# A change to a kernel

A Trainium2 kernel in raw Bass. Each change is traced through the code before it is run; then its result is given, and at the end why.

## The inputs

From the reference program:

~~~python
D_MODEL = 1024
BATCH = 1
SEQ = 512
DEPTH = 2
GRID_W = 64
CTX_LEN = 256
HEAD_DIM = 64
N_HEADS = D_MODEL // HEAD_DIM
A_HEADS = 3 * N_HEADS // 8
A_KV = 2
B_HEADS = N_HEADS // 4
C_HEADS = N_HEADS - A_HEADS - B_HEADS
C_KV = 2
MIX_WIDTH = N_HEADS * HEAD_DIM
WINDOW = 128
A_BLOCK = 128
NA_KH = 8
NA_KW = 16
NA_QCOLS = 16
NA_SLAB = NA_QCOLS + NA_KW
C_BLOCK = 128
FFN_HIDDEN = ((8 * D_MODEL + 3 * 256 - 1) // (3 * 256)) * 256
ROPE_THETA = 10000.0
EPS = 1e-6
NEG_INF = -1e30
_IN_WIDTHS = (A_HEADS * HEAD_DIM, A_KV * HEAD_DIM, A_KV * HEAD_DIM,
              B_HEADS * HEAD_DIM, B_HEADS * HEAD_DIM, B_HEADS * HEAD_DIM,
              C_HEADS * HEAD_DIM, C_KV * HEAD_DIM, C_KV * HEAD_DIM)
IN_WIDTH = sum(_IN_WIDTHS)
IN_SPLIT_POINTS = tuple(int(v) for v in np.cumsum(_IN_WIDTHS)[:-1])
kernel_name = 'hymba_style_diffusion_hybrid_block'
_drawn_inputs = setup_inputs
def setup_inputs(seed: int = 0) -> dict:
    key = jax.random.key(seed)
    ks = jax.random.split(key, 17)
    f32 = jnp.float32
    def nrm(k, shape, s):
        return jax.random.normal(k, shape, f32) * s
    return {
        'x': nrm(ks[0], (BATCH, SEQ, D_MODEL), 1.0),
        'c': nrm(ks[1], (BATCH, D_MODEL), 1.0),
        'ctx': nrm(ks[2], (BATCH, CTX_LEN, D_MODEL), 1.0),
        'c_ctx': nrm(ks[3], (D_MODEL,), 1.0),
        'w_mod': nrm(ks[4], (DEPTH, D_MODEL, 6 * D_MODEL), 0.5 * D_MODEL ** -0.5),
        'b_mod': nrm(ks[5], (DEPTH, 6 * D_MODEL), 0.01),
        'norm_attn': 1.0 + nrm(ks[6], (DEPTH, D_MODEL), 0.01),
        'norm_ffn': 1.0 + nrm(ks[7], (DEPTH, D_MODEL), 0.01),
        'w_in': nrm(ks[8], (DEPTH, D_MODEL, IN_WIDTH), D_MODEL ** -0.5),
        'qk_norm': 1.0 + nrm(ks[9], (DEPTH, 6, HEAD_DIM), 0.01),
        'sink': nrm(ks[10], (DEPTH, A_HEADS), 0.5),
        'rpb': nrm(ks[11], (DEPTH, B_HEADS, 2 * NA_KH - 1, 2 * NA_KW - 1), 0.1),
        'w_out': nrm(ks[12], (DEPTH, MIX_WIDTH, D_MODEL), MIX_WIDTH ** -0.5),
        'w_gate': nrm(ks[13], (DEPTH, D_MODEL, FFN_HIDDEN), D_MODEL ** -0.5),
        'w_up': nrm(ks[14], (DEPTH, D_MODEL, FFN_HIDDEN), D_MODEL ** -0.5),
        'w_down': nrm(ks[15], (DEPTH, FFN_HIDDEN, D_MODEL), FFN_HIDDEN ** -0.5),
    }
def setup_inputs(seed=0):
    import zlib
    import numpy as np
    out = dict(_drawn_inputs(seed))
    spreads = {}
    factors = {'b_mod': 4.519, 'norm_attn': 8.0, 'norm_ffn': 8.0, 'qk_norm': 8.0, 'sink': 8.0, 'rpb': 8.0}
    for name, (base, spread) in spreads.items():
        noise = np.random.default_rng([zlib.crc32(name.encode()), seed]).standard_normal(out[name].shape)
        drawn = base * np.exp(spread * noise) if base else spread * noise
        out[name] = __import__('jax').numpy.asarray(drawn.astype(out[name].dtype))
    for name, factor in factors.items():
        out[name] = (out[name] * factor).astype(out[name].dtype)
    return out
~~~

## The kernel

This version passes the check below. Parts that the changes do not touch are left out, as marked.

~~~python
from contextlib import ExitStack
import numpy as np
import concourse.bass as bass
from concourse import mybir
F32 = mybir.dt.float32
I32 = mybir.dt.int32
F32R = mybir.dt.float32r
F16 = mybir.dt.float16
BF16 = mybir.dt.bfloat16
ALU = mybir.AluOpType
ACT = mybir.ActivationFunctionType
AX_X = mybir.AxisListType.X
P = 128
D = 1024
KT = D // P
LAT, CTX = 512, 256
TOK = LAT + CTX
DEPTH = 2
GRID_W, ROWS = 64, 8
HD = 64
# ... lines 21 to 23 left out
SCALE = HD ** -0.5
NEG = -1e30
LAG = 3
SHIFT = 14 * float(np.log(2.0))
# ... lines 28 to 33 stand in the diff
UNITS_PER_LAYER = 16 + KT + sum(2 * n + KT for n in CHUNKS)
A0, B0, C0 = 0, 640, 1408
QKV = (
    [("v", 0, None, (A0 + 512, A0 + 576)), ("k", 3, 1, (A0 + 384, A0 + 448))]
# ... lines 38 to 47 left out
QK_UNITS = [j for j, (w, *_) in enumerate(QKV) if w[0] != "v"]
N_LOCAL = sum(w in ("kb", "qb") for w, *_ in QKV)
SLAB = [0, 8, 24, 32]
# ... lines 51 to 55 left out
def attention_steps(layer):
    out = []
    def latent(group, q0, kt, v0, o0):
        for i in range(3):
            for half in range(2):
                for qb in range(4):
                    lo, hi = (max(qb - 1, 0), min(qb + 2, 4)) if group == "A" else (0, 4)
# ... lines 63 to 86 left out
    for h in range(4):
        for cb in range(4):
            v0 = V_AT[2 + h // 2] + 64 * (h % 2)
            out.append(dict(group="B", q=Q_HEAD[4 + h // 2][h % 2], k=K_HEAD[6 + h // 2][h % 2], q0=128 * cb,
                            k0=ROWS * SLAB[cb], local=256,
# ... lines 92 to 109 left out
    before = [p for p in STEPS[:g] if p["layer"] == s["layer"]][-2:]
# ... lines 111 to 142 left out
BANK_AT = {item: i for i, item in enumerate(BANKS)}
def trunk(nc, x, c, ctx, c_ctx, w_mod, b_mod, norm_attn, norm_ffn, w_in, qk_norm, sink, rpb, w_out,
          w_gate, w_up, w_down, k_ident, k_pairs, k_swap, k_cos, k_sin, k_window, k_columns, out):
    inv_dram = nc.dram_tensor("inv_rows", [2, 2, TOK], F32, kind="Internal").ap()
    bias_dram = nc.dram_tensor("bias_rows", [DEPTH * 4 * 15, 16 * 48], F32, kind="Internal").ap()
    with ExitStack() as stack:
        at = [(nc.sbuf_base + 63) // 64 * 64]
        def place(name, shape, dt, where=None):
            size = (2 if dt in (F16, BF16) else 4) * int(np.prod(shape[1:]))
            addr = at[0] if where is None else where
            if where is None:
                at[0] += (size + 63) // 64 * 64
            return nc.alloc_sbuf_tensor_at(name, shape, dt, offset=addr)
        def sem(name):
            return stack.enter_context(nc.semaphore(name))
# ... lines 158 to 161 left out
        ident = place("ident", [P, P], F32)
        pair_ones = place("pair_ones", [P, P], F32)
        swap = place("swap", [P, P], F32)
        ones = place("ones", [P, P], F32)
        cos = place("cos", [P, LAT], F32)
        sin = place("sin", [P, LAT], F32)
        window = place("window", [P, 2, P], BF16)
        columns = place("columns", [P, 3, 32], F32)
        eps = place("eps", [P, 1], F32)
        root_first = place("root_first", [P, 1], F32)
# ... lines 172 to 175 left out
        score_scale = place("score_scale", [P, 3, DEPTH * 3], F32)
        v_max = place("v_max", [P, DEPTH * 4, 2], F32)
        v_scale = place("v_scale", [P, DEPTH * 4, 2], F32)
        turnstile = place("turnstile", [P, 1], F32)
        vecs = place("vecs", [P, P + N_ROWS], F32)
        silu_c = place("silu_c", [P, 2 * KT], F32)
# ... lines 182 to 185 left out
        sinks = place("sinks", [P, DEPTH * 6], F32)
        mod = place("mod", [P, DEPTH, N_MOD, 2], F32)
        gain = place("gain", [P, DEPTH, 2, KT, 2], F32)
        norm_at = at[0]
        sq = [place(f"sq{i}", [P, TOK], F32) for i in range(2)]
        root = place("root", [P, TOK], F32)
# ... lines 192 to 198 stand in the diff
        stat = place("stat", [P, 4, 96], F32, a0 + 30912)
        wide = place("wide", [P, 4, ROWS, 48], F32, a0 + 32448)
        o_sum = [place(f"o_sum{i}", [P, 4, HD], F32, a0 + 38592 + i * 1024) for i in range(2)]
        mod_row = [place(f"mod_row{i}", [4, P], F32, a0 + 40640 + i * 512) for i in range(2)]
        b0 = at[0]
        v = place("v", [P, 64 * 128], F16)
        ks = place("ks", [P, 8, 2, TOK], F16)
# ... lines 206 to 211 stand in the diff
        tokens = place("tokens", [P, 6, D], F32, b0)
        raw_q = [place(f"raw_q{i}", [P, TOK], F32, (c0, c0 + 3072, b0 + 40960)[i]) for i in range(3)]
        q_n = [place(f"q_n{i}", [P, LAT], F32, c0 + 6144 + i * 2048) for i in range(2)]
# ... lines 215 to 218 left out
        mod_rows = place("mod_rows", [2, MOD_FIRST * P], F32, c0 + 2048)
        mod_chunk = place("mod_chunk", [P, 8, 2 * P], F32, b0 + 49152)
        mod_acc = place("mod_acc", [P, 2, 2 * P], F32, b0 + 57344)
        silu_g = [place(f"silu_g{i}", [P, TOK], F32, c0 + i * 3072) for i in range(2)]
        prod = [place(f"prod{i}", [P, TOK], F32, c0 + 6144 + i * 3072) for i in range(2)]
        zeros = place("zeros", [P, 1, 64], F32, c0)
# ... lines 225 to 228 left out
        acc = [stack.enter_context(nc.psum_tensor(f"acc{i}", [P, 1024], F32)) for i in range(2)]
        side = stack.enter_context(nc.psum_tensor("side", [P, 1024], F32))
        small = stack.enter_context(nc.psum_tensor("small", [P, 512], F32))
        mod_ps = stack.enter_context(nc.psum_tensor("mod_ps", [P, 512], F32))
        inv_b = [inv, root]
        turned_at = [side[:, 0:512], side[:, 512:1024], mod_ps[:, :]]
# ... lines 235 to 241 stand in the diff
        inv_out = [sem(f"inv_out{i}") for i in range(2)]
        inv_in = [sem(f"inv_in{i}") for i in range(2)]
        mod_start_done, mod_rows_ready, mod_first = sem("mod_start_done"), sem("mod_rows_ready"), sem("mod_first")
        mod_chunk_in, mod_step, mod_sum, mod_late = sem("mod_chunk_in"), sem("mod_step"), sem("mod_sum"), sem("mod_late")
        vecs_in = sem("vecs_in")
        wide_in = sem("wide_in")
        out_in = sem("out_in")
        filled, zeros_set, passed = sem("filled"), sem("zeros_set"), sem("passed")
        hi_w, split_ready, unit_done = sem("hi_w"), sem("split_ready"), sem("unit_done")
        vec_ps, vec_ready, silu_c_ready = sem("vec_ps"), sem("vec_ready"), sem("silu_c_ready")
        masks_ready, sinks_ready = sem("masks_ready"), sem("sinks_ready")
        scale_step, rows_ready, scale_ps, scale_ready = sem("scale_step"), sem("rows_ready"), sem("scale_ps"), sem("scale_ready")
        t_ready, t_hi, t_lo = sem("t_ready"), sem("t_hi"), sem("t_lo")
        stack_in = [sem(f"stack_in{i}") for i in range(2)]
        v_step, v_scaled = sem("v_step"), sem("v_scaled")
        mod_ready, gain_ready = sem("mod_ready"), sem("gain_ready")
        xt_ps, xt_act, xt_dve = sem("xt_ps"), sem("xt_act"), sem("xt_dve")
        sq_ready, ssq_part, root_ready, inv_ready = sem("sq_ready"), sem("ssq_part"), sem("root_ready"), sem("inv_ready")
        inv_spread = sem("inv_spread")
        scaled_ready, h_hi, h_lo = sem("scaled_ready"), sem("h_hi"), sem("h_lo")
        qkv_copied, q_sq, q_ssq, q_root, q_inv = sem("qkv_copied"), sem("q_sq"), sem("q_ssq"), sem("q_root"), sem("q_inv")
        q_normed, q_swapped, q_cos_ready, q_sin_ready, q_ready = (
            sem("q_normed"), sem("q_swapped"), sem("q_cos_ready"), sem("q_sin_ready"), sem("q_ready"))
# ... lines 265 to 276 left out
        def u_in(l):
            return l * (UNITS_PER_LAYER + len(ATTN_MOD))
        def u_mod(n):
            return 16 + n
        def u_out(l):
            return u_in(l) + 16 + (len(ATTN_MOD) if l == 0 else 0)
# ... lines 283 to 286 left out
        def width(l):
            return TOK if l < DEPTH - 1 else LAT
# ... lines 289 to 298 left out
        def by_col(ap):
            return ap.rearrange("p (c r) -> p r c", r=ROWS)
        @block.sync
# ... lines 302 to 314 stand in the diff
                sp.wait_ge(split_ready, u - 1)
                sp.dma_start(raw_w[u % 2][:, :, :], w_mod[ll, :, P * m:P * m + P].rearrange("(k p) n -> p k n", p=P)
                             ).then_inc(raw_in[u % 2], 16)
            def inv_to_dram(l, j):
# ... lines 319 to 322 left out
                sp.wait_ge(q_row, i + 1)
                if i >= 2:
                    sp.wait_ge(inv_in[i % 2], 16 * 2 * (i // 2))
                rows = bass.AP(inv_dram.tensor, (i % 2) * 2 * TOK, [[P, 2 * w // P], [1, P]])
                sp.dma_start(rows, inv_row[i % 2][0:2 * w // P, :]).then_inc(inv_out[i % 2], 16)
            def inv_from_dram(l, j):
# ... lines 329 to 332 left out
                sp.wait_ge(inv_out[i % 2], 16 * (i // 2 + 1))
                if i % N_QK < 2:
                    sp.wait_ge(scaled_ready, (2 * l + 1) * KT)
                else:
                    sp.wait_ge(q_normed, i - 1)
                for half in range(2):
                    src = bass.AP(inv_dram.tensor, (i % 2) * 2 * TOK + half * w, [[0, 64], [1, w]])
                    sp.dma_start(inv_b[i % 2][64 * half:64 * half + 64, 0:w], src).then_inc(inv_in[i % 2], 16)
            def stack_up(l, j):
# ... lines 342 to 347 left out
                for half in range(2):
                    own = q_split[i % 2][64 * half:64 * half + 64]
                    for part in range(2):
                        if kind[0] == "q":
                            sp.dma_start(qs[64 * part:64 * part + 64, Q_HEAD[t][half], 0:w], own[:, part, 0:w]
                                         ).then_inc(stack_in[i % 2], 16)
                        else:
                            for row in range(2):
                                sp.dma_start(ks[64 * row:64 * row + 64, K_HEAD[t][half], part, :], own[:, part, :]
                                             ).then_inc(stack_in[i % 2], 16)
            for l in range(DEPTH):
                def load_out(j):
                    u = u_out(l) + j
                    sp.wait_ge(split_ready, u - 1)
                    for half in range(2):
                        rows = raw_w[u % 2][64 * half:64 * half + 64]
                        for k0, n, r0, step in ((0, 3, 192 * half, 64), (3, 2, 384 + 64 * half, 128), (5, 3, 640 + 192 * half, 64)):
                            src = bass.AP(w_out.tensor, (l * D + r0) * D + P * j, [[D, 64], [step * D, n], [1, P]])
                            sp.dma_start(rows[:, k0:k0 + n, :], src).then_inc(raw_in[u % 2], 16)
                for j, (_, _, _, cols) in enumerate(QKV):
                    u = u_in(l) + j
                    if u >= 2:
                        sp.wait_ge(split_ready, u - 1)
                    for half in range(2):
# ... lines 372 to 377 stand in the diff
                stack_up(l, 8)
                inv_to_dram(l, 12)
                stack_up(l, 9)
                inv_from_dram(l, 12)
                if l == 0:
                    load_mod(0)
                    load_mod(1)
                    sp.wait_ge(bias_rows_in, 16)
# ... lines 386 to 401 left out
                def load_bias(h, r):
                    src = bass.AP(bias_dram.tensor, ((l * 4 + h) * 15 + 7 - r) * 768, [[48, 16], [768, ROWS], [1, 48]])
# ... lines 404 to 445 left out
        def _(pool):
# ... lines 447 to 460 left out
            for l in range(DEPTH):
# ... lines 462 to 496 left out
                def take_output(k):
# ... lines 498 to 510 left out
                    else:
                        pool.tensor_tensor(o[:, 4:6, s["o"]:s["o"] + 2 * HD].rearrange("p t (h d) -> p t h d", h=2),
                                           o_sum[gk % 2][:, :, :].rearrange("p (t h) d -> p t h d", h=2),
                                           r.rearrange("p (t h) d -> p t h d", h=2), ALU.mult).then_inc(o_ready, 1)
# ... lines 515 to 526 left out
                for ch, n in enumerate(CHUNKS):
# ... lines 528 to 531 left out
                    with pool.Fori(0, KT // 2) as d:
                        for s in range(2):
                            u = u_down(l, ch) + s
                            split(s, n, d * 16 + (raw_at(l, ("down", ch), None) + 16), d * 2 + (u - 1), d * 2 + (u + 1))
# ... lines 536 to 541 stand in the diff
            pe.wait_ge(ctx_in, 16)
            for k in range(KT):
                if k >= 2:
                    pe.wait_ge(xt_act if k % 2 == 0 else xt_dve, k // 2)
                for t in range(6):
                    mm = pe.transpose(acc[k % 2][:, P * t:P * t + P], tokens[:, t, P * k:P * k + P], ident[:, :])
                mm.then_inc(xt_ps, 1)
            pe.wait_ge(rows_ready, 1)
            pe.transpose(side[:, 0:N_ROWS], rows_s[:, :], ident[0:N_ROWS, 0:N_ROWS]).then_inc(scale_ps, 1)
# ... lines 551 to 561 left out
            def modulation(n):
                free_bank(("m", n))
                ps = turned_at[BANK_AT["m", n] % 3]
                if n:
                    pe.wait_ge(mod_row_ready, n)
                    pe.matmul(ps[:, P:P + 2], mod_row[(n - 1) % 2][:, :], fold[:, :], start=True, stop=True).then_inc(mod_turned, 1)
# ... lines 568 to 572 left out
                pe.wait_ge(split_ready, u + 1)
                for part in range(2):
                    for k in range(KT):
                        mm = pe.matmul(ps[0:4, 0:P], silu4[:, k, :], split_w[u % 2][:, part, k, :],
# ... lines 577 to 590 stand in the diff
                    pe.wait_ge(scale_ready, 1)
                pe.wait_ge(ssq_part, (nu + 1) * N_ADD)
                for t in range(w // P):
                    pe.matmul(side[:, TOK + t:TOK + t + 1], inv[:, P * t:P * t + P], ones[:, 0:1], start=(t == 0), stop=False)
                pe.wait_ge(sq_ready, (nu + 1) * KT)
                for t in range(w // P):
                    mm = pe.matmul(side[:, TOK + t:TOK + t + 1], sq[(KT - 1) % 2][:, P * t:P * t + P], ones[:, 0:1],
                                   start=False, stop=(t == w // P - 1))
                mm.then_inc(ssq_done, 1)
            def spread_inverse(nu, w):
                pe.wait_ge(inv_ready, nu + 1)
                for t in range(w // P):
                    mm = pe.matmul(side[:, P * t:P * t + P], norm_inv[:, t:t + 1].broadcast_to((P, P)), ident[:, :],
                                   start=True, stop=True)
                mm.then_inc(inv_spread, 1)
            def dense_tile(slot, k, n, moving, w):
                for part in (0, 1, 2):
                    for a, b in ((0, 512), (512, TOK))[:1 if w == LAT else 2]:
                        mm = pe.matmul(acc[slot][:, a:b], split_w[slot][:, part == 2, k, :],
                                       moving[:, part == 1, k, a:b],
                                       start=(k == 0 and part == 0), stop=(k == n - 1 and part == 2))
                if k == n - 1:
                    mm.then_inc(unit_done, 1)
# ... lines 614 to 618 left out
            def dense_pair(w, each_k):
                for k in range(KT + LAG):
                    if k < KT:
                        each_k(k)
                        dense_tile(0, k, KT, act, w)
                    if k >= LAG:
                        dense_tile(1, k - LAG, KT, act, w)
            for l in range(DEPTH):
                if l == 0:
                    pe.wait_ge(silu_c_ready, 1)
                    pe.wait_ge(vec_ready, 1)
# ... lines 630 to 642 stand in the diff
                    kind, t, _, _ = QKV[j]
                    slot = (u_in(l) + j) % 2
                    if kind[0] == "v" and v_before(j):
                        pe.wait_ge(v_ready, l * 4 + v_before(j))
                    if kind[0] == "v":
                        pe.wait_ge(qkv_copied, l * 16 + j + 1)
                        src = raw_q[j % 3]
                        if kind == "v":
                            for i in range(6):
                                mm = pe.transpose(side[:, P * i:P * i + P], src[:, P * i:P * i + P], ident[:, :])
                        else:
                            pe.wait_ge(q_row, l * N_QK + qk_before(j))
                            for i in range(8):
                                a = ROWS * SLAB[i // 2] + P * (i % 2)
                                pe.transpose(side[:, P * i:P * i + P], src[:, a:a + P], ident[:, :])
                            for i in range(2):
                                mm = pe.transpose(mod_ps[:, 256 + P * i:256 + P * i + P], src[:, LAT + P * i:LAT + P * i + P], ident[:, :])
                        mm.then_inc(v_ps, 1)
                    else:
                        pe.wait_ge(q_sq, l * N_QK + qk_before(j) + 1)
                        if l == 0 and qk_before(j) == 0:
                            pe.wait_ge(consts_in, N_CONST * 16)
# ... lines 665 to 670 left out
                        for t in range(tiles):
                            c = t
                            mm = pe.matmul(mod_ps[:, c:c + tiles + 1:tiles], sq[slot][:, P * t:P * t + P],
                                           pair_ones[:, 0:P:64], start=True, stop=True)
                        mm.then_inc(q_ssq, 1)
                def turn_inv(j):
# ... lines 677 to 681 left out
                    pe.transpose(mod_ps[0:n, 32:32 + P], inv_tok[i % 2][:, 0:n], ident[:, :]).then_inc(q_turned, 1)
                def after_norm(j):
# ... lines 684 to 689 left out
                    pe.matmul(small[:, 0:LAT], swap[:, :], q_n[i % 2][:, :], start=True, stop=True).then_inc(q_swapped, 1)
                for j in range(16):
                    if j < 16:
                        u = u_in(l) + j
# ... lines 694 to 699 left out
                            pe.wait_ge(xt_act, 4)
                            pe.wait_ge(xt_dve, 4)
                        else:
# ... lines 703 to 709 stand in the diff
                    after_norm(j - 3)
                    after_copy(j - 1)
                def score(g):
# ... lines 713 to 738 left out
                    for at_, k0, size, first in pieces:
# ... lines 740 to 742 left out
                        mm = pe.matmul(out_, q, ks[:, s["k"], 1, k0:k0 + size], start=False, stop=not masks)
                        for b, which in masks:
                            a = at_ + P * (b - first)
                            mm = pe.matmul(acc[g % 2][:, a:a + P], ident16[:, :], window[:, which, :],
                                           start=False, stop=b == masks[-1][0])
                    mm.then_inc(scores, 1)
                def turn(g):
# ... lines 750 to 752 left out
                    for c, (a, b) in enumerate(s["chunks"], c0_):
# ... lines 754 to 756 left out
                        for t in range(a, b, P):
                            mm = pe.transpose(turned_at[BANK_AT["p", c] % 3][:, t - a:t - a + P], prob[g % 3][:, 1 + t:1 + t + P], ident[:, :])
                        mm.then_inc(prob_ps, 1)
                def weigh(g):
# ... lines 761 to 769 left out
                    for t, vc in enumerate(s["v"]):
                        pe.matmul(small[:, at_:at_ + 128], prob_t[g % 4][:, 0, P * t:P * t + P], v[:, 2 * vc:2 * vc + 128],
                                  start=(t == 0), stop=False)
                        mm = pe.matmul(small[:, at_:at_ + HD], prob_t[g % 4][:, 1, P * t:P * t + P], v[:, 2 * vc:2 * vc + HD],
# ... lines 774 to 792 left out
                def outputs_to_features(m):
                    if m >= 2:
                        pe.wait_ge(ot_lo, l * KT + m - 1)
                    for t in range(n_t):
                        mm = pe.transpose((side, acc[1])[m % 2][:, P * t:P * t + P], o[:, t, P * m:P * m + P], ident[:, :])
# ... lines 798 to 813 left out
                for ch, n in enumerate(CHUNKS):
                    f0 = sum(CHUNKS[:ch])
                    pe.wait_ge(resid, 32 * l + KT * (ch + 1) - 1)
                    def late_modulation():
                        for a in range(2):
                            for b in range(2):
                                mm = pe.matmul(small[:, 2 * a + b:2 * a + b + 1], mod_acc[:, b, P * a:P * a + P],
# ... lines 821 to 857 left out
            for t in range(4):
                pe.wait_ge(resid, 32 * DEPTH)
                if t >= 2:
                    pe.wait_ge(y_act if t % 2 == 0 else y_dve, t // 2)
                for k in range(KT):
                    mm = pe.transpose(acc[t % 2][:, P * k:P * k + P], x_t[:, k, P * t:P * t + P], ident[:, :])
# ... lines 864 to 870 stand in the diff
                sc.dma_start(rows_c[2 * KT:N_ROWS, 64 * half:64 * half + 64], qk_norm.rearrange("l g d -> (l g) d")
                             ).then_inc(vecs_in, 16)
            for l in range(DEPTH):
                r = 64 * l
# ... lines 875 to 891 stand in the diff
                sc.wait_ge(xt_ps, k + 1)
                sc.activation(x_t[:, k, :], acc[0][:, 0:TOK], ACT.Copy).then_inc(xt_act, 1)
            def squares(nu, w, ready):
                for k in range(KT):
                    ready(k)
                    if k == 0:
                        if nu % 2:
                            sc.wait_ge(q_normed, N_QK * (nu // 2 + 1))
                        elif nu:
                            sc.wait_ge(scaled_ready, nu * KT)
                    elif k >= 3:
                        sc.wait_ge(ssq_part, nu * N_ADD + k - 2)
                    elif nu % 2:
                        sc.wait_ge(q_ssq, N_QK * (nu // 2 + 1))
                    elif nu:
                        sc.wait_ge(ssq_done, nu)
                    dst = sq[k % 2] if k else inv
                    sc.activation(dst[:, 0:w], x_t[:, k, 0:w], ACT.Square).then_inc(sq_ready, 1)
            def take_norm_root(nu, w):
                sc.wait_ge(ssq_done, nu + 1)
                if nu:
# ... lines 913 to 920 stand in the diff
                                          bias=mod[:, l, 3 * KT * (nu % 2) + k, b:b + 1])
                    i.then_inc(h_hi, 1)
            for l in range(DEPTH):
                def ready(k, l=l):
                    if l == 0:
                        sc.wait_ge(xt_act if k % 2 == 0 else xt_dve, k // 2 + 1)
                        if k == 0:
# ... lines 928 to 943 stand in the diff
                    i = l * N_QK + qk_before(j)
                    w = TOK if QKV[j][0][0] == "k" else width(l)
                    n = 2 * w // P
# ... lines 947 to 949 left out
                    sc.activation(root_tok[i % 2][:, 0:n], mod_ps[:, 0:n], ACT.Sqrt, bias=eps[:, 0:1],
                                  scale=1.0 / HD).then_inc(q_root, 1)
                def take_row(j):
# ... lines 953 to 959 left out
                    sc.activation(inv_row[i % 2][0:n, :], mod_ps[0:n, 32:32 + P], ACT.Copy).then_inc(q_row, 1)
                def round_high(j):
# ... lines 962 to 968 left out
                    sc.activation(q_split[i % 2][:, 0, 0:w], q_raw[i % 2][:, 0:w], ACT.Copy).then_inc(t_hi, 1)
                for j in range(16):
                    take_root(j - 1)
                    if j < 16:
                        kind, t, _, _ = QKV[j]
                        slot = (u_in(l) + j) % 2
# ... lines 975 to 980 stand in the diff
                            sc.wait_ge(v_scaled, vi + 1)
                        if j >= 3 and QKV[j - 3][0][0] == "v":
                            sc.wait_ge(v_ps, l * 4 + v_before(j - 2))
                        elif j >= 3:
                            sc.wait_ge(q_normed, l * N_QK + qk_before(j - 2))
                        if kind == "vb":
                            sc.activation(by_col(raw[:, 0:LAT]), acc[slot][:, 0:LAT].rearrange("p (r c) -> p r c", r=ROWS), ACT.Copy, scale=vs)
                            sc.activation(raw[:, LAT:TOK], acc[slot][:, LAT:TOK], ACT.Copy, scale=vs).then_inc(qkv_copied, 1)
                        elif kind == "v":
                            sc.activation(raw[:, 0:w], acc[slot][:, 0:w], ACT.Copy, scale=vs).then_inc(qkv_copied, 1)
                        else:
                            sc.activation(raw[:, 0:w], acc[slot][:, 0:w], ACT.Copy).then_inc(qkv_copied, 1)
# ... lines 993 to 1000 left out
                def softmax(g):
# ... lines 1002 to 1006 left out
                    src = acc[g % 2][:, SINK_COL:SINK_COL + 1 + n] if s["sink"] else acc[g % 2][:, 0:n]
                    sc.activation(prob[g % 3][:, 1 - s["sink"]:1 + n], src, ACT.Exp, bias=stat[:, 1, i:i + 1],
                                  scale=score_scale[:, 0, gi:gi + 1], accum_out=stat[:, 2, i:i + 1]).then_inc(exps, 1)
                def take_modulation(n):
                    ps = turned_at[BANK_AT["m", n] % 3]
# ... lines 1012 to 1075 left out
            for t in range(0, 4, 2):
                sc.wait_ge(y_ps, t + 1)
                sc.activation(tokens[:, t, :], acc[0][:, :], ACT.Copy).then_inc(y_act, 1)
        @block.vector
        def _(ve):
# ... lines 1081 to 1083 left out
            ve.tensor_copy(vecs[:, :], small[:, 0:P + N_ROWS]).then_inc(vec_ready, 1)
# ... lines 1085 to 1088 left out
            ve.tensor_scalar(row_max[0:N_ROWS, 1:2], row_max[0:N_ROWS, 0:1], 2.0 ** -11, 2.0 ** -30, ALU.mult, ALU.max).then_inc(scale_step, 1)
# ... lines 1090 to 1092 left out
            ve.wait_ge(filled, 2)
            ve.tensor_scalar(rows_s[:, :], ones[0:N_ROWS, :], row_max[0:N_ROWS, 2:3], None, ALU.mult).then_inc(rows_ready, 1)
            for k in range(1, KT, 2):
                ve.wait_ge(xt_ps, k + 1)
# ... lines 1097 to 1106 stand in the diff
                ve.scalar_tensor_tensor(out=gain[:, l, which, :, :], in0=mod[:, l, m0:m0 + KT, :], scalar=1.0, in1=g,
                                        op0=ALU.add, op1=ALU.mult).then_inc(gain_ready, 1)
            ve.wait_ge(vec_ready, 1)
            ve.wait_ge(silu_c_ready, 1)
            by_k = silu_c[:, :].rearrange("p (b k) -> p k b", b=2)
# ... lines 1112 to 1114 left out
            ve.tensor_tensor(fold[:, :], ident[0:4, 0:2], ident[0:4, 2:4], ALU.add).then_inc(silu_split, 1)
            def add_square(nu, k, w):
                ve.wait_ge(sq_ready, nu * KT + k + 1)
                if k >= 2:
                    ve.wait_ge(ssq_part, nu * N_ADD + k - 1)
                ve.tensor_tensor(inv[:, 0:w], inv[:, 0:w], sq[k % 2][:, 0:w], ALU.add).then_inc(ssq_part, 1)
            for k in range(1, KT - 1):
                add_square(0, k, TOK)
            def finish_scales():
                ve.wait_ge(consts_in, N_CONST * 16)
                ve.tensor_copy(ident16[:, :], ident[:, :])
                ve.tensor_copy(window[:, :, :], window32[:, :, :]).then_inc(masks_ready, 1)
# ... lines 1127 to 1129 left out
                ve.scalar_tensor_tensor(out=isig, in0=pairs[:, :, 0:1], scalar=1.0 / SCALE, in1=pairs[:, :, 1:2],
                                        op0=ALU.mult, op1=ALU.mult).then_inc(scale_ready, 1)
# ... lines 1132 to 1134 left out
                ve.tensor_scalar(score_scale[:, 2, :], score_scale[:, 0, :], -1.0, None, ALU.mult).then_inc(scale_ready, 1)
                for l in range(DEPTH):
                    ve.tensor_scalar(sinks[:, 6 * l:6 * l + 6], sinks[:, 6 * l:6 * l + 6], score_scale[:, 1, 3 * l:3 * l + 1], None,
                                     ALU.mult).then_inc(sinks_ready, 1)
                g = vecs[:, P + 2 * KT:P + N_ROWS]
                ve.tensor_tensor(g, g, q_scale[:, 2 * KT:N_ROWS], ALU.mult).then_inc(scale_ready, 1)
                ve.wait_ge(sinks_ready, DEPTH)
                ve.wait_ge(scale_ready, 5)
            def normed(nu, l, w):
                ve.wait_ge(root_ready, nu + 1)
# ... lines 1145 to 1158 stand in the diff
                    for b, a0_, a1_ in parts(w):
                        i = ve.scalar_tensor_tensor(out=act[:, 1, k, a0_:a1_], in0=scaled[k % 2][:, a0_:a1_],
                                                    scalar=mod[:, l, 3 * KT * (nu % 2) + k, b:b + 1],
# ... lines 1162 to 1167 stand in the diff
                        i = ve.scalar_tensor_tensor(out=scaled[k % 2][:, a0_:a1_], in0=x_t[:, k, a0_:a1_],
# ... lines 1169 to 1175 stand in the diff
                for b, a0_, a1_ in parts(w):
                    i = ve.scalar_tensor_tensor(out=xk[:, a0_:a1_], in0=acc[slot][:, a0_:a1_], scalar=gate_tile[:, b:b + 1],
                                                in1=xk[:, a0_:a1_], op0=ALU.mult, op1=ALU.add)
                i.then_inc(resid, 1)
            for l in range(DEPTH):
                w = width(l)
                normed(2 * l, l, TOK)
                def take_values(j):
# ... lines 1184 to 1186 left out
                    slot = (u_in(l) + j) % 2
                    if kind[0] == "v":
# ... lines 1189 to 1192 left out
                        pieces = [(0, 12, side[:, :])] if kind == "v" else [(0, 16, side[:, :]), (16, 20, mod_ps[:, 256:])]
                        out_ = v[:, 128 * b0_:128 * (b0_ + nb)].rearrange("p (b s d) -> p b s d", s=2, d=HD)
                        for b_, e_, ps in pieces:
                            mm = ve.tensor_copy(out_[:, b_:e_, 0, :], ps[:, 0:(e_ - b_) * HD].rearrange("p (b d) -> p b d", d=HD))
                        mm.then_inc(v_hi, 1)
                        ve.wait_ge(v_hi, l * 4 + i + 1)
                        for b_, e_, ps in pieces:
                            mm = ve.tensor_tensor(out_[:, b_:e_, 1, :], ps[:, 0:(e_ - b_) * HD].rearrange("p (b d) -> p b d", d=HD),
# ... lines 1201 to 1365 left out
                for ch, n in enumerate(CHUNKS):
# ... lines 1367 to 1404 left out
                    if ch == len(CHUNKS) - 1 and l < DEPTH - 1:
                        for j in range(KT):
                            ve.wait_ge(unit_done, u_down(l, ch) + j + 1)
                            residual(j % 2, x_t[:, j, :], l, mod[:, l, 5 * KT + j, :], w)
# ... lines 1409 to 1411 left out
                    with ve.Fori(0, KT // 2) as d:
                        for s in range(2):
                            ve.wait_ge(unit_done, d * 2 + (u_down(l, ch) + s + 1))
                            residual(s, x_t[:, bass.ds(d * 2 + s, 1), :].rearrange("p a t -> p (a t)"), l,
                                     mod[:, l, bass.ds(d * 2 + (5 * KT + s), 1), :].rearrange("p a t -> p (a t)"), w)
                if l == 0:
                    ve.wait_ge(mod_sum, FT)
                    m = N_FFN_MOD - 2
                    ve.tensor_tensor(mod[:, 1, m:m + 2, :], small[:, 0:4].rearrange("p (a b) -> p a b", b=2),
                                     vecs[:, 64 + m:66 + m].rearrange("p (m a) -> p m a", a=1).broadcast_to((P, 2, 2)),
                                     ALU.add).then_inc(mod_late, 1)
                    ve.wait_ge(mod_late, FT)
                    ve.wait_ge(mod_step, 16 * FT)
                    gains(1, 0)
                    gains(1, 1)
            for t in range(1, 4, 2):
# ... lines 1428 to 1434 stand in the diff
    p = np.arange(P)
    ident = np.eye(P, dtype=f)
    pairs = (p[:, None] // 64 == p[None, :] // 64).astype(f)
    swap = (p[:, None] == (p[None, :] ^ 32)).astype(f)
# ... lines 1439 to 1441 left out
    cos = np.ascontiguousarray(np.cos(ang).astype(f).T[p % 32])
    sin = np.ascontiguousarray(np.sin(ang).astype(f).T[p % 32] * np.where(p % 64 < 32, f(-1), f(1))[:, None])
    i = np.arange(P)
    window = np.stack([np.where(i[None, :] >= i[:, None], 0, NEG), np.where(i[None, :] <= i[:, None], 0, NEG)], 1).astype(f)
    columns = np.zeros((P, 3, 32), f)
    for cb in (0, 1, 3):
# ... lines 1448 to 1451 left out
        columns[:, VARIANT[cb]] = np.where(ok, 0, NEG)
    return {"k_ident": ident, "k_pairs": pairs, "k_swap": swap, "k_cos": cos, "k_sin": sin.astype(f),
# ... lines 1454 to 1470 left out
~~~

## The check

Each version is built for the chip and then run in the instruction-level simulator with its race detector on. The run must end, and the outputs must be finite and agree with the reference within bounds. A version can fail by a data race, a semaphore race, a deadlock, NaN or inf, wrong values, a read of memory that it has not written, or a refusal by the build. The simulator fills memory that was never written with NaN and refuses most reads of bytes that still belong to an earlier tile.

## Change 1, to the kernel above

~~~diff
--- before.py
+++ after.py
@@ -28,6 +28,8 @@
 SINK_COL = 127
 N_MOD = 6 * KT
 MOD_FIRST = 2 * KT
+N_START = 4
+START_TILES = KT // N_START
 N_FFN_MOD = 2 * FT
 N_ADD = KT - 2
 ATTN_MOD = [(0, m) for m in range(MOD_FIRST, N_MOD)] + [(1, m) for m in range(N_FFN_MOD, N_MOD)]
@@ -192,7 +194,7 @@
         inv = place("inv", [P, TOK], F32)
         a0 = at[0]
         act = place("act", [P, 2, KT, TOK], F32R)
-        mod_start = [place(f"mod_start{i}", [P, 8, 4 * P], F32, a0 + i * 16384) for i in range(3)]
+        mod_start = [None] * N_START
         prob = [place(f"prob{i}", [P, TOK + 4], F32, a0 + i * 3136) for i in range(3)]
         prob_t = [place(f"prob_t{i}", [P, 2, TOK], F16, a0 + (9408, 12480, 15552, 41664)[i]) for i in range(4)]
         bias = [place(f"bias{i}", [P, 3, 256], F32, a0 + 18624 + i * 3072) for i in range(4)]
@@ -206,6 +208,8 @@
         qs = place("qs", [P, 16, TOK], F16)
         window32 = place("window32", [P, 2, P], F32, b0 + 45056)
         inv_row = [place(f"inv_row{i}", [12, P], F32, b0 + 46080 + i * 512) for i in range(2)]
+        for i, where in enumerate((a0, b0 + 24576, b0 + 40960, b0)):
+            mod_start[i] = place(f"mod_start{i}", [P, 8, 4 * P], F32, where)
         c0 = at[0]
         o = place("o", [P, 6, D], F32)
         hidden = place("hidden", [P, 2, 8, TOK], F32R, b0)
@@ -235,7 +239,8 @@
         consts_in, zero_in, rows_in, bias_rows_in = sem("consts_in"), sem("zero_in"), sem("rows_in"), sem("bias_rows_in")
         x_in, ctx_in = sem("x_in"), sem("ctx_in")
         raw_in = [sem(f"raw_in{i}") for i in range(2)]
-        mod_start_in = [sem(f"mod_start_in{i}") for i in range(3)]
+        mod_start_in = [sem(f"mod_start_in{i}") for i in range(N_START)]
+        ident_in = sem("ident_in")
         ssq_done, mod_row_ready, mod_turned = sem("ssq_done"), sem("mod_row_ready"), sem("mod_turned")
         q_turned, q_row, silu_split = sem("q_turned"), sem("q_row"), sem("silu_split")
         mod_taken = sem("mod_taken")
@@ -302,13 +307,24 @@
         def _(sp):
             sp.dma_start(tokens[:, 0:4, :], x[0].rearrange("(t p) d -> p t d", p=P)).then_inc(x_in, 16)
             sp.dma_start(tokens[:, 4:6, :], ctx[0].rearrange("(t p) d -> p t d", p=P)).then_inc(ctx_in, 16)
-            sp.wait_ge(vecs_in, N_VECS * 16)
-            for i in range(MOD_FIRST // 4):
-                if i >= 3:
-                    sp.wait_ge(mod_start_done, i - 2)
-                sp.dma_start(mod_start[i % 3][:, :, :],
-                             w_mod[0, :, 512 * i:512 * i + 512].rearrange("(k p) n -> p k n", p=P)
-                             ).then_inc(mod_start_in[i % 3], 16)
+            def load_start(i):
+                n = START_TILES * P
+                for s in range(2):
+                    sp.dma_start(mod_start[i][:, :, s * n:s * n + n],
+                                 w_mod[0, :, D * s + n * i:D * s + n * i + n].rearrange("(k p) n -> p k n", p=P)
+                                 ).then_inc(mod_start_in[i], 16)
+            for i in range(N_START - 1):
+                load_start(i)
+            for dst, src in ((pair_ones, k_pairs), (swap, k_swap), (cos, k_cos), (sin, k_sin)):
+                sp.dma_start(dst[:, :], src[:, :]).then_inc(consts_in, 16)
+            sp.dma_start(window32[:, :, :], k_window[:, :, :]).then_inc(consts_in, 16)
+            sp.dma_start(columns[:, :, :], k_columns[:, :, :]).then_inc(consts_in, 16)
+            sp.dma_start(sinks[:, :], bass.AP(sink.tensor, 0, [[0, P], [1, DEPTH * 6]])).then_inc(consts_in, 16)
+            sp.wait_ge(xt_ps, KT)
+            load_start(N_START - 1)
+            n_rows = DEPTH * 4 * 15
+            sp.wait_ge(zeros_set, 1)
+            sp.dma_start(bias_dram.rearrange("a (b c) -> a b c", c=64), zeros[0:n_rows, :, :].broadcast_to((n_rows, 12, 64))).then_inc(zero_in, 16)
             def load_mod(n):
                 ll, m = ATTN_MOD[n]
                 u = u_mod(n)
@@ -372,6 +388,10 @@
                         sp.dma_start(raw_w[u % 2][:, :, 64 * half:64 * half + 64],
                                      w_in[l, :, cols[half]:cols[half] + 64].rearrange("(k p) n -> p k n", p=P)
                                      ).then_inc(raw_in[u % 2], 16)
+                    if u == 1:
+                        sp.wait_ge(zero_in, 16)
+                        sp.dma_start(bass.AP(bias_dram.tensor, 1, [[768, n_rows], [49, 16], [1, 31]]),
+                                     bass.AP(rpb.tensor, 0, [[31, n_rows], [0, 16], [1, 31]])).then_inc(bias_rows_in, 16)
                     inv_to_dram(l, j - 5)
                     stack_up(l, j - 8)
                     inv_from_dram(l, j - 5)
@@ -536,6 +556,7 @@
         @block.tensor
         def _(pe):
             pe.wait_ge(vecs_in, N_VECS * 16)
+            pe.wait_ge(ident_in, 16)
             pe.transpose(small[:, 0:P], rows_v[:, :], ident[:, :])
             pe.transpose(small[:, P:P + N_ROWS], rows_c[:, :], ident[0:N_ROWS, 0:N_ROWS]).then_inc(vec_ps, 1)
             pe.wait_ge(x_in, 16)
@@ -577,14 +598,20 @@
                                        start=(part == 0 and k == 0), stop=(part == 1 and k == KT - 1))
                 mm.then_inc(unit_done, 1)
             def first_modulations(i):
-                pe.wait_ge(mod_start_in[i % 3], 16 * (i // 3 + 1))
-                if i >= 2:
-                    pe.wait_ge(mod_rows_ready, i - 1)
-                ps = (small, mod_ps)[i % 2]
+                pe.wait_ge(mod_start_in[i], 32)
+                if i:
+                    pe.wait_ge(mod_rows_ready, i)
                 for k in range(KT):
-                    mm = pe.matmul(ps[0:2, :], silu_c[:, k::KT], mod_start[i % 3][:, k, :],
+                    mm = pe.matmul(small[0:2, :], silu_c[:, k::KT], mod_start[i][:, k, :],
                                    start=(k == 0), stop=(k == KT - 1))
                 mm.then_inc(mod_start_done, 1)
+            def turn_first_modulations(i):
+                pe.wait_ge(mod_rows_ready, i + 1)
+                if i:
+                    pe.wait_ge(mod_ready, i)
+                for a in range(2 * START_TILES):
+                    mm = pe.transpose(mod_ps[:, 2 * a:2 * a + 2], mod_rows[:, 512 * i + P * a:512 * i + P * a + P], ident[0:2, 0:2])
+                mm.then_inc(mod_first, 1)
             def sum_squares(nu, w):
                 if nu == 0:
                     pe.wait_ge(filled, 2)
@@ -630,13 +657,16 @@
                     first_modulations(0)
                 sum_squares(2 * l, TOK)
                 if l == 0:
-                    for i in range(1, MOD_FIRST // 4):
-                        first_modulations(i)
-                    pe.wait_ge(mod_rows_ready, MOD_FIRST // 4)
-                    for m in range(MOD_FIRST):
-                        mm = pe.transpose(mod_ps[:, 2 * m:2 * m + 2], mod_rows[:, P * m:P * m + P], ident[0:2, 0:2])
-                    mm.then_inc(mod_first, 1)
+                    turn_first_modulations(0)
                 spread_inverse(2 * l, TOK)
+                if l == 0:
+                    first_modulations(1)
+                def in_tile(k):
+                    if l == 0 and k in (1, 3, 5):
+                        turn_first_modulations((k + 1) // 2)
+                    if l == 0 and k in (2, 4):
+                        first_modulations(k // 2 + 1)
+                    pe.wait_ge(h_lo, 2 * l * KT + k + 1)
                 def after_copy(j):
                     if not 0 <= j < 16:
                         return
@@ -703,7 +733,7 @@
                             pe.wait_ge(resid, 32 * l)
                         if j == 0:
                             pe.wait_ge(split_ready, u + 2)
-                            dense_pair(TOK, lambda k: pe.wait_ge(h_lo, 2 * l * KT + k + 1))
+                            dense_pair(TOK, in_tile)
                         elif j >= 2:
                             dense(u % 2, 8, act, TOK if QKV[j][0][0] != "q" else width(l),
                                   lambda k: turn_inv(j - 2) if k == 4 else None)
@@ -864,7 +894,7 @@
                 mm.then_inc(y_ps, 1)
         @block.scalar
         def _(sc):
-            sc.dma_start(ident[:, :], k_ident[:, :]).then_inc(vecs_in, 16)
+            sc.dma_start(ident[:, :], k_ident[:, :]).then_inc(ident_in, 16)
             sc.dma_start(rows_c[0:KT, :], c[0].rearrange("(k p) -> k p", p=P)).then_inc(vecs_in, 16)
             sc.dma_start(rows_c[KT:2 * KT, :], c_ctx.rearrange("(k p) -> k p", p=P)).then_inc(vecs_in, 16)
             for half in range(2):
@@ -875,17 +905,6 @@
                 sc.dma_start(rows_v[r:r + 48, :], b_mod[l].rearrange("(k p) -> k p", p=P)).then_inc(vecs_in, 16)
                 sc.dma_start(rows_v[r + 48:r + 56, :], norm_attn[l].rearrange("(k p) -> k p", p=P)).then_inc(vecs_in, 16)
                 sc.dma_start(rows_v[r + 56:r + 64, :], norm_ffn[l].rearrange("(k p) -> k p", p=P)).then_inc(vecs_in, 16)
-            for dst, src in ((pair_ones, k_pairs), (swap, k_swap), (cos, k_cos), (sin, k_sin)):
-                sc.dma_start(dst[:, :], src[:, :]).then_inc(consts_in, 16)
-            sc.dma_start(window32[:, :, :], k_window[:, :, :]).then_inc(consts_in, 16)
-            sc.dma_start(columns[:, :, :], k_columns[:, :, :]).then_inc(consts_in, 16)
-            sc.dma_start(sinks[:, :], bass.AP(sink.tensor, 0, [[0, P], [1, DEPTH * 6]])).then_inc(consts_in, 16)
-            sc.wait_ge(zeros_set, 1)
-            n_rows = DEPTH * 4 * 15
-            sc.dma_start(bias_dram.rearrange("a (b c) -> a b c", c=64), zeros[0:n_rows, :, :].broadcast_to((n_rows, 12, 64))).then_inc(zero_in, 16)
-            sc.wait_ge(zero_in, 16)
-            sc.dma_start(bass.AP(bias_dram.tensor, 1, [[768, n_rows], [49, 16], [1, 31]]),
-                         bass.AP(rpb.tensor, 0, [[31, n_rows], [0, 16], [1, 31]])).then_inc(bias_rows_in, 16)
             sc.wait_ge(vec_ready, 1)
             sc.activation(silu_c[:, :], vecs[:, P:P + 2 * KT], ACT.Silu).then_inc(silu_c_ready, 1)
             for k in range(0, KT, 2):
@@ -913,8 +932,10 @@
                     sc.wait_ge(inv_ready, nu)
                 sc.activation(norm_root[:, 0:w // P], side[:, TOK:TOK + w // P], ACT.Sqrt, bias=eps[:, 0:1],
                               scale=1.0 / D).then_inc(root_ready, 1)
-            def shifted(nu, l, w):
+            def shifted(nu, l, w, ahead=None):
                 for k in range(KT):
+                    if ahead:
+                        ahead(k)
                     sc.wait_ge(scaled_ready, nu * KT + k + 1)
                     for b, a0_, a1_ in parts(w):
                         i = sc.activation(act[:, 0, k, a0_:a1_], scaled[k % 2][:, a0_:a1_], ACT.Identity,
@@ -928,16 +949,17 @@
                             sc.wait_ge(filled, 2)
                     else:
                         sc.wait_ge(resid, 32 * l - KT + k + 1)
-                if l:
-                    sc.activation(root_first[:, :], eps[:, 0:1], ACT.Sqrt)
+                if l == 0:
+                    sc.wait_ge(filled, 2)
+                sc.activation(root_first[:, :], eps[:, 0:1], ACT.Sqrt)
                 squares(2 * l, TOK, ready)
+                def take_rows(i):
+                    sc.wait_ge(mod_start_done, i + 1)
+                    sc.activation(mod_rows[:, 512 * i:512 * i + 512], small[0:2, :], ACT.Copy).then_inc(mod_rows_ready, 1)
+                if l == 0:
+                    take_rows(0)
                 take_norm_root(2 * l, TOK)
-                if l == 0:
-                    for i in range(MOD_FIRST // 4):
-                        sc.wait_ge(mod_start_done, i + 1)
-                        sc.activation(mod_rows[:, 512 * i:512 * i + 512], (small, mod_ps)[i % 2][0:2, :],
-                                      ACT.Copy).then_inc(mod_rows_ready, 1)
-                shifted(2 * l, l, TOK)
+                shifted(2 * l, l, TOK, lambda k: take_rows(k // 2 + 1) if l == 0 and k in (0, 2, 4) else None)
                 def take_root(j):
                     if not 0 <= j < 16 or QKV[j][0][0] == "v":
                         return
@@ -975,6 +997,8 @@
                         raw = raw_q[j % 3]
                         w = TOK if kind[0] != "q" else width(l)
                         sc.wait_ge(unit_done, u_in(l) + j + 1)
+                        if u_in(l) + j == 0:
+                            sc.wait_ge(zero_in, 16)
                         if kind[0] == "v":
                             vi = l * 4 + v_before(j)
                             vs = v_scale[:, vi, 0:1]
@@ -1097,10 +1121,18 @@
                 ve.tensor_copy(x_t[:, k, :], acc[1][:, 0:TOK]).then_inc(xt_dve, 1)
             ve.wait_ge(scale_ps, 1)
             ve.tensor_copy(q_scale[:, :], side[:, 0:N_ROWS]).then_inc(scale_ready, 1)
-            def modulations(n, l, m0, m1):
-                b = vecs[:, 64 * l + m0:64 * l + m1].rearrange("p (m a) -> p m a", a=1).broadcast_to((P, m1 - m0, 2))
-                ps = mod_ps[:, 2 * m0:2 * m1].rearrange("p (m a) -> p m a", a=2)
-                ve.tensor_tensor(mod[:, l, m0:m1, :], ps, b, ALU.add).then_inc(mod_ready, 1)
+            def modulations(i):
+                two = dict(s=2, a=2)
+                k0, k1 = START_TILES * i, START_TILES * (i + 1)
+                b = vecs[:, 0:MOD_FIRST].rearrange("p (s k a) -> p s k a", s=2, a=1)[:, :, k0:k1, :].broadcast_to((P, 2, START_TILES, 2))
+                ps = mod_ps[:, 0:4 * START_TILES].rearrange("p (s k a) -> p s k a", **two)
+                ve.tensor_tensor(mod[:, 0, 0:MOD_FIRST, :].rearrange("p (s k) a -> p s k a", s=2)[:, :, k0:k1, :], ps, b,
+                                 ALU.add).then_inc(mod_ready, 1)
+                ve.wait_ge(mod_ready, i + 1)
+                g = vecs[:, 48 + k0:48 + k1].rearrange("p (m a) -> p m a", a=1).broadcast_to((P, START_TILES, 2))
+                ve.scalar_tensor_tensor(out=gain[:, 0, 0, k0:k1, :], in0=mod[:, 0, KT + k0:KT + k1, :], scalar=1.0, in1=g,
+                                        op0=ALU.add, op1=ALU.mult).then_inc(gain_ready, 1)
+                ve.wait_ge(gain_ready, i + 1)
             def gains(l, which):
                 m0 = KT * (1 + 3 * which)
                 g = vecs[:, 64 * l + 48 + KT * which:64 * l + 56 + KT * which].rearrange("p (m a) -> p m a", a=1).broadcast_to((P, KT, 2))
@@ -1145,14 +1177,10 @@
                 if nu:
                     ve.wait_ge(inv_spread, nu)
                 ve.reciprocal(norm_inv[:, 0:w // P], norm_root[:, 0:w // P]).then_inc(inv_ready, 1)
-                if nu == 0:
-                    ve.wait_ge(mod_first, 1)
-                    modulations(0, 0, 0, MOD_FIRST)
-                    ve.wait_ge(mod_ready, 1)
-                    gains(0, 0)
                 ve.wait_ge(inv_spread, nu + 1)
-                ve.wait_ge(gain_ready, [1, 2, 4, 4][nu])
-                if nu == 0:
+                if nu:
+                    ve.wait_ge(gain_ready, N_START + (1 if nu == 1 else 3))
+                else:
                     ve.wait_ge(xt_act, 4)
                 def lo(k):
                     ve.wait_ge(h_hi, nu * KT + k + 1)
@@ -1162,6 +1190,11 @@
                                                     in1=act[:, 0, k, a0_:a1_].bitcast(F32), op0=ALU.add, op1=ALU.subtract)
                     i.then_inc(h_lo, 1)
                 for k in range(KT):
+                    if nu == 0 and k % START_TILES == 0:
+                        if k:
+                            lo(k - 1)
+                        ve.wait_ge(mod_first, k // START_TILES + 1)
+                        modulations(k // START_TILES)
                     if k >= 2:
                         ve.wait_ge(h_lo, nu * KT + k - 1)
                     for b, a0_, a1_ in parts(w):
@@ -1169,7 +1202,7 @@
                                                     scalar=gain[:, l, nu % 2, k, b:b + 1], in1=side[:, a0_:a1_],
                                                     op0=ALU.mult, op1=ALU.mult)
                     i.then_inc(scaled_ready, 1)
-                    if k:
+                    if k and (nu or k % START_TILES):
                         lo(k - 1)
                 lo(KT - 1)
             def residual(slot, xk, l, gate_tile, w):
@@ -1428,7 +1461,7 @@
                 ve.wait_ge(y_ps, t + 1)
                 ve.tensor_copy(tokens[:, t, :], acc[1][:, :]).then_inc(y_dve, 1)
 N_ROWS = 2 * KT + DEPTH * 6
-N_VECS = 5 + 3 * DEPTH
+N_VECS = 4 + 3 * DEPTH
 N_CONST = 7
 def shape_constants():
     f = np.float32
~~~

### Trace

1. Hunks in order.
 - Constants: `N_START = 4`, `START_TILES = 2`.
 - `mod_start`: three ring slots at a0 become four tiles at a0, b0+24576, b0+40960 and b0.
 - Semaphores: four `mod_start_in`, plus `ident_in`.
 - sync queue: `load_start(0..2)`, then the constant loads moved from the scalar queue, then `load_start(3)` and the zero fill; the rpb load goes to unit 1.
 - tensor: an `ident_in` wait; `first_modulations` uses only `small`; `turn_first_modulations` uses `mod_ps`; both are interleaved through `in_tile`.
 - scalar: its constant loads leave; `take_rows` is interleaved into `shifted`; a `zero_in` wait is added before unit 0's copy.
 - vector: `modulations(i)` works on quarters and writes `mod` and `gain`; `normed` is re-staged.
 - `N_VECS` goes from 5+3·DEPTH to 4+3·DEPTH.

2. Vector loads. `ident` now increments `ident_in`, so one DMA leaves `vecs_in` and `N_VECS` falls by one. The tensor engine waits for both `vecs_in` and `ident_in` before its first transpose. The count closes.

3. New tile sizes. `[P, 8, 4 * P]` in F32 is 8·512·4 = 16384 bytes per partition. The spans are:
 - `mod_start0`: a0 to a0+16384
 - `mod_start1`: b0+24576 to b0+40960
 - `mod_start2`: b0+40960 to b0+57344
 - `mod_start3`: b0 to b0+16384

 What else lives there early? `tokens` is 6·1024·4 = 24576 bytes from b0, so it ends exactly where `mod_start1` starts. `mod_start3` lies on `tokens`, and `sp.wait_ge(xt_ps, KT)` holds its load until the last transpose has read `tokens`.

4. `mod_start0` lies on `act`. Can `shifted` write `act[:, 0, 0, :]` while the matmuls still read tile 0? That write needs `scaled_ready` 1, which follows `modulations(0)`, which waits for `mod_first` 1; that needs `mod_rows_ready` 1, from `take_rows(0)`, which waits for `mod_start_done` 1. Tile 0 is consumed by then.

5. `mod_start2` has other tenants, among them `raw_q[2]` at b0+40960, `window32` at b0+45056, and `inv_row` at b0+46080 and b0+46592. `raw_q[2]` is written by `raw_q[j % 3]` at j = 2, after unit 2 is done, which comes after the pair containing `first_modulations(2)`. `inv_row` is written later again, behind a norm root. Those two are ordered.

6. `window32` is `[P, 2, P]` F32 at b0+45056: 1024 bytes, to b0+46080, which is wholly inside b0+40960..57344. Who writes it, and when? The sync queue runs, in order:
 - `for i in range(N_START - 1): load_start(i)`, whose i = 2 trip issues two DMAs into `mod_start[2]`;
 - four loads for `pair_ones`, `swap`, `cos` and `sin`;
 - `sp.dma_start(window32[:, :, :], k_window[:, :, :]).then_inc(consts_in, 16)`.

 The first wait in this new stretch is `sp.wait_ge(xt_ps, KT)`, after the window load. Nothing waits for `mod_start_in[2]` or for the tile's reader before the window write.

7. Do the bytes of the individual DMAs really meet? With n = 256, the s = 0 transfer of `load_start(2)` writes `mod_start[2][:, k, 0:256]`, that is byte offsets k·2048 to k·2048+1024 in each partition. The window's offset is 45056−40960 = 4096 = 2·2048. So it covers exactly k = 2, columns 0 to 255, of the s = 0 transfer: 1024 bytes on every partition, on every run.

8. Does queue order serialise the two writes? The Trainium skill's DMA page says that descriptors start in ring order but a later one may finish its write before an earlier one, and that only waiting on the completion semaphore gives an order. There is no such wait, so this is an unordered write against write.

9. The readers are exposed as well. `first_modulations(2)` waits only for `mod_start_in[2]` reaching 32 and then reads `mod_start[2][:, 2, :]`. Nothing orders the window DMA after that read. On the other side, `ve.tensor_copy(window[:, :, :], window32[:, :, :])` waits for all seven `consts_in` DMAs and would find either the masks or weights. One location cannot serve both. If the window lands last, the k = 2 weights for that quarter become 0 and −1e30; if it lands first, the attention mask becomes weights.

10. Was it safe before? The old tiles ended at a0+49152, the end of `act`, whose size is 2·8·768·4 = 49152; `window32` lies past b0. The old layout kept them apart, so the overlap belongs to this change.

11. The remaining places, briefly. Tensor/scalar/vector staging:
 - Trip 0: `first_modulations(0)`, `take_rows(0)`, turn 0, `modulations(0)`.
 - Middle: `take_rows(1)` at k = 0 needs `first_modulations(1)`, issued after `spread_inverse`. Turn 1 at k = 1 comes before that trip's `h_lo` wait. The vector engine issues `lo(1)` and then waits for `mod_first` 2 at k = 2. `first_modulations(2)` stands before the k = 2 `h_lo` wait, and `take_rows(2)` stands at k = 2.
 - Last: `first_modulations(3)` at k = 4, turn 3 at k = 5, `modulations(3)` at k = 6.

 No cycle appears.

12. PSUM reuse: `small` is rewritten only after `mod_rows_ready` i, and `mod_ps` only after `mod_ready` i. `gain_ready` reaches 4 from the quarters, so the wait at nu = 1 becomes 5 and the later ones 7, matching the four later `gains`. `zeros` at c0 is read by the fill DMA; `raw_q[0]` shares c0, and the new `zero_in` wait before unit 0's copy closes that. `mod_rows` overlaps `raw_q[0]` from c0+2048, but turn 3 precedes unit 0's last matmul.

13. Weighing. The only fault found is `window32` against `mod_start2`: certain overlap, two DMAs back to back on one queue with no completion wait, at the start of the kernel. Wrong or huge values would follow from it, but the detector should meet the unordered DMA writes first. The forecast is a data race.

Verdict before the run: it fails with a data race (chance of passing: 3 in 100).

### Result

The version failed with a data race.

~~~text
RaceCondition: Single-core race (core 0)
WRITE(window32_109) without proper synchronization with prior op WRITE(mod_start2_114) that updates mod_start_in2 to 16, but this WRITE only waited on mod_start_in2 >= 0. Both are SDMA packets (numbered per (queue, engine) ring, over the whole run, in the order their producers registered them): prior is packets on HWDGE queue of SP (qSPDynamicHW) engines 0,1,2,3,4,5,6,7,8,9,10,11,12,13,14,15 (#6 on engine 0); current is packets on HWDGE queue of SP (qSPDynamicHW) engines 0,1,2,3,4,5,6,7,8,9,10,11,12,13,14,15 (#12 on engine 0): same ring (engine 0), but no packet from #6 up to (not including) # [cut]
Prior Instruction I-151 :  SP DMACopy out=[dt.float32@mod_start2_114_set:[[4096, 128], [512, 8], [1, 256]]] in=[dt.float32@in_w_mod_set+512:[[6144, 128], [786432, 8], [1, 256]]] queue=qSPDynamicHW mode=Copy oob_is_err=True cce_op=AluOpType.bypass single_packet=False ant_dge_precooked=True  update:S[mod_start_in2]+=16
Current Instruction I-157 :  SP DMACopy out=[dt.float32@window32_109_set:[[256, 128], [1, 256]]] in=[dt.float32@in_k_window_set:[[256, 128], [1, 256]]] queue=qSPDynamicHW mode=Copy oob_is_err=True cce_op=AluOpType.bypass single_packet=False ant_dge_precooked=True  update:S[consts_in]+=16
~~~

## Trying a fix

Steps 6 to 9 found it: I-157 writes `window32` over bytes of I-151, the s = 0 half of `load_start(2)`, with `mod_start_in2` awaited only to 0. A repair must hold the mask load until `first_modulations(2)` has read its tile.

~~~diff
--- before.py
+++ after.py
@@ -318,5 +318,4 @@
             for dst, src in ((pair_ones, k_pairs), (swap, k_swap), (cos, k_cos), (sin, k_sin)):
                 sp.dma_start(dst[:, :], src[:, :]).then_inc(consts_in, 16)
-            sp.dma_start(window32[:, :, :], k_window[:, :, :]).then_inc(consts_in, 16)
             sp.dma_start(columns[:, :, :], k_columns[:, :, :]).then_inc(consts_in, 16)
             sp.dma_start(sinks[:, :], bass.AP(sink.tensor, 0, [[0, P], [1, DEPTH * 6]])).then_inc(consts_in, 16)
@@ -393,4 +392,6 @@
                         sp.dma_start(bass.AP(bias_dram.tensor, 1, [[768, n_rows], [49, 16], [1, 31]]),
                                      bass.AP(rpb.tensor, 0, [[31, n_rows], [0, 16], [1, 31]])).then_inc(bias_rows_in, 16)
+                        sp.wait_ge(mod_start_done, 3)
+                        sp.dma_start(window32[:, :, :], k_window[:, :, :]).then_inc(consts_in, 16)
                     inv_to_dram(l, j - 5)
                     stack_up(l, j - 8)
~~~

`mod_start_done` 3 follows both halves of tile 2 and its reader. Units 0 and 1 are queued before this wait, so the first dense pair can reach it. `finish_scales` runs after `normed(0)`, and `consts_in` still totals seven DMAs. The fourth `mod_start_done` increment follows the third on the tensor engine. The remaining risks are an early `consts_in` wait in a left-out line and another race hidden behind this one; passing is likely. Chance of passing: 84 in 100.

The patched version passed the check.

The pass confirms that holding the mask load until `mod_start_done` is 3 removes the race; the patched version was not run on a chip. The patch cures the fault. It gives up the early mask load, and the sync queue now also waits there before unit 2's load. Giving `window32` free bytes outside the tile would also mend it, so "must hold the mask load" in the try is too strict. That `finish_scales` runs after `normed(0)` is inferred: its call is in a left-out line.

## Why change 1 failed

The rule that decides the case comes from the DMA skill page: a later descriptor may finish its write before an earlier one, and placing both DMAs on one queue is no substitute for a wait that follows the earlier DMA's completion semaphore. Before the change, separate bytes protected these lines; no wait did.

A chip would be harmed: two live contents share one address. If the window lands last, `first_modulations(2)` can take 0 and -1e30 as weights; if it lands first, the mask copy can take weights. No chip run shows this.

The trace in hindsight. The forecast before the first run was right. Step 6 decided it, and step 7 counted the shared bytes of the two writes that the message then named. Step 8 rests on the completion rule, and the message agrees.

Step 12 is false in "matching the four later `gains`". The quarters bring `gain_ready` to 4 and the last wait is `N_START` + 3 = 7, so three later increments match. `gains(1, 0)` and `gains(1, 1)` are printed; the third call is likely in left-out lines. Step 9 is false in "waits only": for i = 2 `first_modulations` also waits for `mod_rows_ready` 2, which does not order the window DMA either. Step 13 is false in "back to back": five DMAs, I-152 to I-156, stand between the two writes, with no wait among them.

The patched version's pass leaves the staging of step 11 and the reuse in step 12 unflagged by the checker.

To carry over. When a load buffer is moved onto shared memory or other loads are moved beside it, compare its byte span with the destination of every DMA, on any queue, that can be in flight before its reader has finished, constants included. Where spans meet, look for a wait that follows both the first DMA's completion semaphore and its reader; a wait on the reader alone is enough when the reader itself waited for that DMA, as with `mod_start_done` 3 here.
